# A change to a kernel

A Trainium2 kernel in Tile for eight cores. Each change is traced through the code before it is run; then its result is given, and at the end why.

## The inputs

From the reference program:

~~~python
D_MODEL = 1024
BATCH = 1
SEQ = 256
DEPTH = 1
SSM_EXPAND = 2
SSM_D_INNER = SSM_EXPAND * D_MODEL
SSM_HEAD_DIM = 64
SSM_HEADS = SSM_D_INNER // SSM_HEAD_DIM
SSM_GROUPS = 4
SSM_STATE = 128
SSM_CONV = 4
SSM_CHUNK = 128
SSM_CONV_DIM = SSM_D_INNER + 2 * SSM_GROUPS * SSM_STATE
ATT_HEADS = 16
ATT_HEAD_DIM = 64
ATT_WIDTH = ATT_HEADS * ATT_HEAD_DIM
IDX_HEADS = 8
IDX_HEAD_DIM = 64
TOPK_MAX = 256
Q_BLOCK = 128
NEG_INF = -1e30
MEM_LEN = 256
X_HEADS = 4
X_HEAD_DIM = D_MODEL // X_HEADS
MOE_GROUPS = 4
MOE_EXPERTS_PER_GROUP = 8
MOE_EXPERTS = MOE_GROUPS * MOE_EXPERTS_PER_GROUP
MOE_TOPK = 2
MOE_HIDDEN = 512
EPS = 1e-6
IN_SPLIT_SIZES = (SSM_D_INNER, SSM_CONV_DIM, SSM_HEADS,
                  ATT_WIDTH, ATT_HEAD_DIM, ATT_HEAD_DIM,
                  IDX_HEADS * IDX_HEAD_DIM, IDX_HEAD_DIM, IDX_HEADS,
                  D_MODEL, D_MODEL)
D_IN_PROJ = sum(IN_SPLIT_SIZES)
kernel_name = "hybrid_ssd_dsa_hmoe_block"
~~~

## The kernel

This version passes the check below. Parts that the changes do not touch are left out, as marked.

~~~python
import numpy as np
import ml_dtypes
import concourse.bass as bass
from concourse import mybir
import concourse.kernels.custom_comms.mesh as mesh
F32 = mybir.dt.float32
BF = mybir.dt.bfloat16
AF = mybir.ActivationFunctionType
ALU = mybir.AluOpType
AX = mybir.AxisListType
GROUPS = [list(range(8))]
CORES = ("core_a", "core_b", "hbm")
NEG = -1e30
# ... lines 14 to 20 stand in the diff
        "a_log": (None, CORES),
        "d_skip": (None, CORES),
        "w_e_gate": (None, CORES, None, None),
# ... lines 24 to 26 left out
def _consts():
# ... lines 28 to 36 left out
    cb = np.zeros((128, 1408), np.float32)
# ... lines 38 to 43 left out
    for i in range(2):
        for rh in range(2):
            a = i * 2 + rh
            for r4 in range(4):
                h = 2 * (4 * rh + r4) + i
                sl = np.float32(2.0) ** np.float32(-8.0 * (h + 1) / 16.0)
                hi = np.float32(bf(sl))
                mid = np.float32(bf(sl - hi))
                lo = np.float32(bf(sl - hi - mid))
# ... lines 53 to 59 left out
    hs = np.zeros((4, 256), np.float32)
    hb = np.zeros((128, 512), np.float32)
    for h in range(4):
# ... lines 63 to 74 stand in the diff
class _Act:
    ANY = (AF.Copy, AF.Identity, AF.Square, AF.Relu, AF.Abs)
    def __init__(self, tc, eng):
        self.tc, self.eng, self.load, self.users = tc, eng, None, []
        self.copy, self.dma_start = eng.copy, eng.dma_start
    def order(self, a, b, sync=False):
        kind = mybir.DependencyClass.Sync if sync else mybir.DependencyClass.NoSync
        self.tc.add_manual_dep(a, b.name, mybir.DependencyInfo(kind, mybir.DependencyReason.DATA), reason="order")
    def activation(self, out, in_, func, **kw):
        i = self.eng.activation(out, in_, func, **kw).ins
        if func not in self.ANY:
            if self.load is not None:
                self.order(i, self.load)
            self.users.append(i)
        return i
# ... lines 90 to 94 left out
def kernel(tc, ins, outs):
    nc = tc.nc
    V, T, G, S = nc.vector, nc.tensor, nc.gpsimd, nc.sync
    A = _Act(tc, nc.scalar)
    E = mybir.EngineType
    cf_np, cb_np, hs_np, own_np = _consts()
    cf_d = nc.inline_tensor(cf_np, "c_f32")
    cb_d = nc.inline_tensor(cb_np, "c_bf16")
# ... lines 103 to 108 left out
    with sbp as sp, rp as reg, psp as pp:
        def sb(shape, dt, name):
            return sp.tile(shape, dt, name=name)
        off = [0]
        def at(kb):
            off[0] = int(kb * 1024)
        def rsb(shape, dt, name):
            n = int(np.prod(shape[1:])) * mybir.dt.size(dt)
            n = (n + 31) // 32 * 32
            o = off[0]
            off[0] += n
            return reg.tile(shape, dt, name=name, offset=o)
        def bank(i, shape=(128, 512), dt=F32):
            return pp.tile(list(shape), dt, name="b%d" % i, tag="b%d" % i, bufs=1)
        def bc(ap, shape, axis):
            return ap.unsqueeze(axis).to_broadcast(shape)
        def rows(ap):
            return ap.rearrange("o (r c) -> (o r) c", c=128)
        def allgather(o, i, stream):
            mesh.tile_mesh_allgather_device(tc, o, i, "R p f -> S p R f", replica_groups=GROUPS, stream=stream)
        def alltoall(o, i, stream):
            mesh.tile_mesh_alltoall_device(tc, o, i, replica_groups=GROUPS, stream=stream)
        hist = []
        def bulk(o, i, depth=3):
            d = S.dma_start(out=o, in_=i)
            if len(hist) >= depth:
                tc.add_manual_dep(d.ins, hist[-depth].name, mybir.DependencyInfo(mybir.DependencyClass.Sync, mybir.DependencyReason.DATA),
                                  reason="bulk loads leave the rings short")
            hist.append(d.ins)
# ... lines 138 to 141 left out
        cb = sb([128, 1920], BF, "cb")
        gmx = sb([128, 8], BF, "gmx")
        cf = sb([128, 392], F32, "cf")
        S.dma_start(out=xbt[:, 0, :], in_=xv[:, 0, :])
        A.dma_start(out=cb[:, 0:128], in_=cb_d[:, 0:128])
        S.dma_start(out=xbt[:, 1, :], in_=xv[:, 1, :])
        A.dma_start(out=gmx[:], in_=ins["norm_mix"][:, :].rearrange("o (c p) -> p (o c)", p=128))
        A.dma_start(out=cf[:], in_=cf_d[:, :])
        pid = S.partition_id()
        grp = pid // 2
        A.table("natural_log_exp_and_others")
        w_in = ins["w_in"][0].rearrange("(k p) n -> p k n", p=128)
# ... lines 154 to 162 left out
        wg = rsb([128, 8, 256], BF, "wg")
        G.memset(wqd[:, :, 0:64], 0.0)
        S.dma_start(out=wkk[:, :, 0:64], in_=w_in[:, :, 6176:6240])
        S.dma_start(out=wkk[:, :, 64:128], in_=w_in[:, :, 6816:6880])
        S.dma_start(out=wv[:], in_=w_in[:, :, 6240:6304])
        S.dma_start(out=wqd[:, :, 64:128], in_=w_in[:, :, bass.ds(pid * 64 + 6304, 64)])
# ... lines 169 to 177 stand in the diff
        cwv = ins["conv_w"][0]
        crow = sb([4, 128], BF, "crow")
        prow = sb([42, 128], BF, "prow")
        G.memset(prow[:], 0.0)
        S.dma_start(out=cwr[0:2, :], in_=cwv[bass.ds(pid * 256, 256), :].rearrange("(r c) k -> r (c k)", c=128))
        S.dma_start(out=cwr[2:3, :], in_=cwv[bass.ds(grp * 128 + 2048, 128), :].rearrange("(r c) k -> r (c k)", c=128))
        S.dma_start(out=cwr[3:4, :], in_=cwv[bass.ds(grp * 128 + 2560, 128), :].rearrange("(r c) k -> r (c k)", c=128))
        S.dma_start(out=crow[0:2, :], in_=rows(ins["conv_b"][:, bass.ds(pid * 256, 256)]))
        S.dma_start(out=crow[2:3, :], in_=rows(ins["conv_b"][:, bass.ds(grp * 128 + 2048, 128)]))
        S.dma_start(out=crow[3:4, :], in_=rows(ins["conv_b"][:, bass.ds(grp * 128 + 2560, 128)]))
        S.dma_start(out=wxx[:], in_=w_in[:, :, bass.ds(pid * 256 + 2048, 256)])
        for i, n in enumerate(["norm_x", "norm_mem", "norm_moe"]):
            G.dma_start(out=prow[8 * i + 8:8 * i + 16, :], in_=rows(ins[n][:, :]))
        hp = sb([4, 3], BF, "hp")
# ... lines 192 to 207 stand in the diff
        at(24)
# ... lines 209 to 214 stand in the diff
        def wload(name, key):
            t = rsb([128, 8, 1024], BF, name)
            v = ins[key][0].rearrange("(k p) n -> p k n", p=128)
# ... lines 218 to 224 left out
        wr = sb([128, 8, 36], BF, "wr")
        G.dma_start(out=wr[:, :, 0:4], in_=ins["w_rg"][0].rearrange("(k p) n -> p k n", p=128))
        G.dma_start(out=wr[:, :, 4:36], in_=ins["w_re"][0].rearrange("(k p) n -> p k n", p=128))
# ... lines 228 to 248 stand in the diff
        one = sb([128, 1], F32, "one")
        V.memset(one[:], 1.0)
        lnq = sb([128, 1], F32, "lnq")
# ... lines 252 to 257 stand in the diff
        V.memset(warm[:], 0.0)
        wps = bank(0, (128, 256))
        for _ in range(28):
            T.matmul(wps[:], warm[:, 0:128], warm[:], start=True, stop=True)
        at(100)
# ... lines 263 to 268 stand in the diff
        gs = rsb([128, 384], F32, "gs")
        xdt = rsb([128, 2, 256], F32, "xdt")
        ee0 = off[0]
# ... lines 272 to 275 left out
        off[0] = ee0
        ees = [rsb([128, 384], F32, "ee%d" % i) for i in range(4)]
        thz = rsb([128, 2, 256], F32, "thz")
        y2 = rsb([128, 2, 256], F32, "y2")
        ysq = rsb([128, 2, 256], F32, "ysq")
        yh = rsb([128, 2, 2, 256], BF, "yh")
# ... lines 282 to 289 left out
        s3 = sb([128, 256], BF, "s3")
# ... lines 291 to 303 stand in the diff
        ssx = sb([128, 3], F32, "ssx")
        at(122)
# ... lines 306 to 316 left out
        for tb in range(2):
# ... lines 318 to 348 left out
        S.dma_start(out=kd[64:128, :], in_=kkn[0:64, :])
        G.memset(st[:], 0.0)
        G.memset(on4[:], 1.0)
# ... lines 352 to 371 stand in the diff
        alltoall(qir[:], qis[:].rearrange("p (s f) -> p s f", s=8), "q")
        V.tensor_copy(dtb[:], hp[:])
        A.activation(ea[:], dtb[:, 1:2], AF.Exp)
# ... lines 375 to 386 left out
        T.transpose(small[:, 256:298], prow[:], identb[0:42, 0:42])
        cw_ps = small[:, 320:340].rearrange("p (k b) -> p k b", k=5)
# ... lines 389 to 413 stand in the diff
        A.copy(s3[0:4, :], tm[32:36, :])
# ... lines 415 to 432 left out
        def topk(n):
            for _ in range(n):
                if tki[0] < 16:
                    r = tki[0] // 2
                    if tki[0] % 2 == 0:
                        V.max(m8[:, r, :], wk[:, r % 2, :])
                    else:
                        V.match_replace(wk[:, (r + 1) % 2, :], m8[:, r, :], wk[:, r % 2, :], -3e38)
# ... lines 441 to 449 stand in the diff
            A.activation(ee[:, 256:384], ep[:, 256:384], AF.Exp, bias=nacs[:, 1, h:h + 1])
        at(96)
        rl = rsb([128, 2, 256], F32, "rl")
        wk = rsb([32, 2, 256], F32, "wk")
# ... lines 454 to 470 left out
        for rh in range(2):
            T.matmul(ixp[:, rh, :], qir[64:128, 4 * rh:4 * rh + 4, :], kkn[64:128, :], start=True, stop=True)
        wst = bank(5, (128, 160))
        wtp = wst[:, 0:2]
        stp = wst[:, 32:160].rearrange("p (b f) -> p b f", b=2)
        for rh in range(2):
            T.matmul(wtp[:, rh:rh + 1], qir[32:33, 4 * rh:4 * rh + 4, :], onesf[32:33, 0:1], start=True, stop=True)
        for tb in range(2):
            T.transpose(stp[:, tb, :], st[:, 128 * tb:128 * tb + 128], identf[0:64, 0:64])
# ... lines 480 to 487 left out
        ip = bank(1, (32, 256))
        for rh in range(2):
            T.matmul(ip[:], selw[:, rh, :], rl[:, rh, :], start=(rh == 0), stop=(rh == 1))
        ctanh(0)
# ... lines 492 to 501 stand in the diff
        T.matmul(gp[:, 0:256], xact[:, 2, 0:128], xact[:, 3, :], start=True, stop=True)
        T.matmul(gp[:, 256:384], xact[:, 2, 128:256], xact[:, 3, 128:256], start=True, stop=True)
# ... lines 504 to 509 stand in the diff
        xtp = bank(3, (128, 2, 256))
        for tb in range(2):
# ... lines 512 to 524 stand in the diff
        A.activation(thz[:], zp[:], AF.Tanh, scale=0.5)
        yp = [bank(7, (128, 256)), bank(4, (128, 256))]
        def ypm(j):
            for i in range(2):
                h = 2 * j + i
                T.matmul(yp[j][64 * i:64 * i + 64, :], xdt[:, 0, 64 * h:64 * h + 64], ees[h][:, 0:256], start=True, stop=False)
# ... lines 531 to 541 stand in the diff
        blk(gpp[:, 0, :], wg, 0, 128)
        topk(2)
# ... lines 544 to 550 left out
        def y2b(j):
            V.scalar_tensor_tensor(yh[:, 1, j, :], y2[:, j, :], par[:, 40 + j:41 + j], yh[:, 0, j, :], ALU.mult, ALU.subtract)
        y2a(0)
# ... lines 554 to 592 stand in the diff
        prev = None
        for a in (0, 2, 1, 3):
            V.tensor_reduce(nms[a][:], aps[a], AX.X, ALU.max, negate=True)
            A.activation(pes[a][:], aps[a], AF.Exp, bias=nms[a][:], accum_out=sms[a][:])
            if prev is not None:
                V.reciprocal(sms[prev][:], sms[prev][:])
                V.tensor_scalar(pes[prev][:], pes[prev][:], sms[prev][:], None, ALU.mult)
# ... lines 600 to 646 stand in the diff
        H = [slice(0, 4), slice(4, 8)]
# ... lines 648 to 651 left out
        def proj(w, h, bk, pre=None):
# ... lines 653 to 665 left out
        def add_x1(p):
            T.matmul(p[:, :, 0, :], identf, x1[:].rearrange("p c t -> p (c t)"), start=False, stop=False)
        def psum2(o, p, s):
# ... lines 669 to 728 stand in the diff
            T.matmul(rcp[32 * h:32 * h + 32, :], xred[:], onesf[:, 0:1], start=True, stop=True, tile_position=(0, 32 * h))
# ... lines 730 to 741 left out
        for (kb, qb) in ((0, 0), (1, 0), (0, 1)):
            for db in range(2):
                for h in range(4):
# ... lines 745 to 750 stand in the diff
        at(141)
# ... lines 752 to 773 left out
        xop = proj(wxo, oxh, 1, add_x1)
        x2 = sb([128, 8, 32], F32, "x2")
        at(72)
        ta = rsb([128, 8, 256], BF, "ta")
        tt = rsb([128, 2, 1024], BF, "tt")
        xe = rsb([128, 8, 128], BF, "xe")
# ... lines 780 to 805 stand in the diff
        V.scalar_tensor_tensor(gk[:], lg[:, 0:4], gmx_[:], cf[0:32, 360:364], ALU.is_ge, ALU.mult)
# ... lines 807 to 828 left out
        V.scalar_tensor_tensor(sx[:], erp[:], 2e38, eex[:], ALU.is_gt, ALU.mult, accum_out=den[:])
        V.tensor_tensor(den[:], den[:], gsum[:], ALU.mult)
# ... lines 831 to 839 stand in the diff
            p = bank(5 + tb, (128, 1024), BF)
# ... lines 841 to 876 stand in the diff
                    for i in range(4):
# ... lines 878 to 883 stand in the diff
                V.tensor_reduce(cnt_i[:], rkp[0:1, 2, :], AX.X, ALU.max)
# ... lines 885 to 888 left out
            def gu(p, b, lo, n):
                for k in range(8):
# ... lines 891 to 906 stand in the diff
                    A.copy(hT[:, 0:2, :], p[:])
# ... lines 908 to 917 left out
            for c2 in range(4):
# ... lines 919 to 923 left out
                pv = p[:].rearrange("p c (s t) -> p c s t", s=8)
                if not first:
                    V.tensor_tensor(o, pv, o, ALU.add)
                elif c2 % 2 == 0:
                    last[1] = A.copy(o, pv).ins
# ... lines 929 to 934 stand in the diff
        with tc.If(cnt > CAP):
# ... lines 936 to 969 stand in the diff
~~~

## The check

Each version is built for the chip and then run in the instruction-level simulator with its race detector on. The run must end, and the outputs must be finite and agree with the reference within bounds. A version can fail by a data race, a semaphore race, a deadlock, NaN or inf, wrong values, a read of memory that it has not written, or a refusal by the build. The simulator fills memory that was never written with NaN and refuses most reads of bytes that still belong to an earlier tile. Tile gives a tile its slot at its first write; tiles of one tag take their slots in the order in which the code first writes them, while other ready work may be reordered; a deadlock over slots is found when the kernel is built.

## Change 1, to the kernel above

~~~diff
--- before.py
+++ after.py
@@ -14,7 +14,6 @@
 CAP = 32
 def input_shard_spec():
     return {
-        "mem": (None, CORES, None),
         "w_ssm_out": (None, CORES, None),
         "ssm_norm": (None, CORES),
         "dt_bias": (None, CORES),
@@ -63,12 +62,13 @@
         for r in (0, 32, 64):
             hb[r + h, h * 128:(h + 1) * 128] = 1.0
         hs[h, h * 64:(h + 1) * 64] = 0.5
-    own = np.zeros((8, 32, 516), np.float32)
+    own = np.zeros((8, 33, 517), np.float32)
+    own[:, 32, 516] = 1.0
     for c in range(8):
         tt = c * 32 + np.arange(32)
         nc_ = t[None, :] > tt[:, None]
-        own[c, :, 0:256] = np.where(nc_, NEG, 0.0)
-        own[c, :, 256:512] = nc_
+        own[c, 0:32, 0:256] = np.where(nc_, NEG, 0.0)
+        own[c, 0:32, 256:512] = nc_
         for e in range(4):
             own[c, 4 * c + e, 512 + e] = 1.0
     return cf, np.concatenate([cb, hb], 1).astype(bf), hs, own
@@ -169,9 +169,6 @@
         S.dma_start(out=wqd[:, :, 0:4], in_=w_in[:, :, bass.ds(pid * 4 + 5120, 4)])
         S.dma_start(out=wqd[:, :, 32:33], in_=w_in[:, :, bass.ds(pid + 6880, 1)])
         S.dma_start(out=wq[:], in_=w_in[:, :, bass.ds(pid * 128 + 5152, 128)])
-        mb_ = sb([128, 256], BF, "mb_")
-        for q in range(4):
-            S.dma_start(out=mb_[32 * q:32 * q + 32, :], in_=ins["mem"][0][:, 256 * q:256 * q + 256])
         S.dma_start(out=wB[:], in_=w_in[:, :, bass.ds(grp * 128 + 4096, 128)])
         S.dma_start(out=wC[:], in_=w_in[:, :, bass.ds(grp * 128 + 4608, 128)])
         cwr = sb([4, 512], BF, "cwr")
@@ -192,16 +189,21 @@
         for i, n in enumerate(["dt_bias", "a_log", "d_skip"]):
             G.dma_start(out=hp[:, i:i + 1], in_=ins[n][:, :].rearrange("o h -> h o"))
         G.dma_start(out=prow[32:40, :], in_=ins["norm_final"][:].rearrange("(r c) -> r c", c=128))
+        gfb = sb([128, 256], BF, "gfb")
+        for q in range(4):
+            G.dma_start(out=gfb[32 * q:32 * q + 32, :], in_=ins["norm_final"][256 * q:256 * q + 256].unsqueeze(0).to_broadcast([32, 256]))
         G.dma_start(out=prow[40:42, :], in_=rows(ins["ssm_norm"][:, :]))
         hs = sb([4, 256], F32, "hs")
         S.dma_start(out=hs[:], in_=hs_d[:, :])
-        S.dma_start(out=cb[:, 128:1920], in_=cb_d[:, 128:1920])
-        own = sb([32, 516], F32, "own")
+        S.dma_start(out=cb[:, 128:640], in_=cb_d[:, 128:640])
+        S.dma_start(out=cb[0:68, 1408:1920], in_=cb_d[0:68, 1408:1920])
+        own = sb([33, 517], F32, "own")
         S.dma_start(out=own[:], in_=own_d[bass.ds(pid, 1), :, :].rearrange("o p f -> (o p) f"))
         for k in range(0, 8, 4):
             bulk(wz[:, k:k + 4, :], w_in[:, k:k + 4, bass.ds(pid * 256, 256)])
-        bulk(wg[:, :, 0:128], w_in[:, :, bass.ds(pid * 128 + 6888, 128)])
-        bulk(wg[:, :, 128:256], w_in[:, :, bass.ds(pid * 128 + 7912, 128)])
+        for k in range(0, 8, 4):
+            bulk(wg[:, k:k + 4, :], w_in[:, k:k + 4, bass.ds(pid * 256 + 6888, 256)])
+        S.dma_start(out=cb[0:35, 640:1408], in_=cb_d[0:35, 640:1408])
         xb = sb([32, 1024], BF, "xb")
         S.dma_start(out=xb[:], in_=x_d[bass.ds(pid * 32, 32), :])
         w_xkv = ins["w_xkv"][0].rearrange("(k p) n -> p k n", p=128)
@@ -209,6 +211,9 @@
         wxkv = rsb([128, 8, 256], BF, "wxkv")
         bulk(wxkv[:, :, 0:128], w_xkv[:, :, bass.ds(pid * 128, 128)])
         bulk(wxkv[:, :, 128:256], w_xkv[:, :, bass.ds(pid * 128 + 1024, 128)])
+        mbt = sb([128, 2, 1024], BF, "mbt")
+        for b in range(2):
+            bulk(mbt[:, b, :], ins["mem"][0][128 * b:128 * b + 128, :])
         wso = rsb([128, 2, 1024], BF, "wso")
         for k in range(2):
             bulk(wso[:, k, :], ins["w_ssm_out"][0, 128 * k:128 * k + 128, :])
@@ -228,21 +233,20 @@
         rb = sb([1, 36], BF, "rb")
         G.dma_start(out=rb[:, 0:4], in_=ins["b_rg"][:, :])
         G.dma_start(out=rb[:, 4:36], in_=ins["b_re"][:, :])
-        we = {}
-        def eload(e, kb):
-            at(kb)
-            g = rsb([128, 8, 512], BF, "eg%d" % e)
-            u = rsb([128, 8, 512], BF, "eu%d" % e)
-            d = rsb([128, 4, 1024], BF, "ed%d" % e)
-            for t, n, k in ((g, "w_e_gate", 4), (u, "w_e_up", 4), (d, "w_e_down", 2)):
-                v = ins[n][0, e].rearrange("(k p) n -> p k n", p=128)
-                k //= 2
-                for j in range(4):
-                    bulk(t[:, j * k:j * k + k, :], v[:, j * k:j * k + k, :], 4)
-            we[e] = (g, u, d)
+        we = [[None] * 3 for _ in range(4)]
+        def eloads():
+            for kb, part in ((0, ((0, 0), (0, 1), (0, 2))), (96, ((0, 3), (1, 0), (1, 1))), (24, ((1, 2), (1, 3), (2, 0))), (48, ((2, 1), (2, 2), (2, 3)))):
+                at(kb)
+                for (b, e) in part:
+                    t = rsb([128, 4, 1024] if b == 2 else [128, 8, 512], BF, "we%d_%d" % (b, e))
+                    k = 1 if b == 2 else 2
+                    v = ins[("w_e_gate", "w_e_up", "w_e_down")[b]][0, e].rearrange("(k p) n -> p k n", p=128)
+                    for j in range(4):
+                        bulk(t[:, j * k:j * k + k, :], v[:, j * k:j * k + k, :], 4)
+                    we[e][b] = t
         identb, onesb, umat = cb[:, 0:128], cb[:, 128:256], cb[:, 256:384]
         maskneg = cb[:, 384:640]
-        hsb = cb[:, 1408:1920].rearrange("p (h m) -> p h m", h=4)
+        hsb = cb[0:68, 1408:1920].rearrange("p (h m) -> p h m", h=4)
         identf, onesf = cf[:, 0:128], cf[:, 128:256]
         eps = sb([128, 1], F32, "eps")
         V.memset(eps[:], 1e-6)
@@ -252,6 +256,8 @@
         V.memset(lnq[:], float(np.log(1.0 / 16.0)))
         lnh = sb([128, 1], F32, "lnh")
         V.memset(lnh[:], float(np.log(0.5)))
+        mhalf = sb([128, 2], F32, "mhalf")
+        V.memset(mhalf[:], -0.5)
         mk = sb([32, 8], F32, "mk")
         V.memset(mk[:], NEG)
         warm = sb([128, 256], BF, "warm")
@@ -263,6 +269,7 @@
         xg = rsb([128, 2, 8, 256], BF, "xg")
         xact = rsb([128, 4, 256], F32, "xact")
         cas4 = [rsb([128, 256], F32, "ca%d" % i) for i in range(4)]
+        wtmp = rsb([128, 4, 256], F32, "wtmp")
         at(120)
         ths4 = [rsb([128, 256], F32, "th%d" % i) for i in range(3)]
         ths4.append(ths4[0])
@@ -291,13 +298,17 @@
         sr = sb([64, 256], F32, "sr")
         tm = sb([64, 256], BF, "tm")
         ma0 = off[0]
-        ma = rsb([128, 8, 512], BF, "ma")
+        mT = rsb([128, 8, 256], BF, "mT")
+        smat = rsb([128, 2, 4, CAP], BF, "smat")
+        sw = rsb([128, 2, 4, CAP], BF, "sw")
+        swt = rsb([128, 256], BF, "swt")
+        hT = rsb([128, 4, 128], BF, "hT")
         kvr0 = off[0]
         kvr = rsb([128, 8, 1024], BF, "kvr")
         end = off[0]
         gsend = rsb([128, 8, 64], F32, "gsend")
         grecv = rsb([128, 8, 64], F32, "grecv")
-        sched = tc.manual_schedule(engines={E.PE, E.Activation, E.DVE, E.Pool})
+        sched = tc.manual_schedule(engines={E.PE, E.Activation, E.DVE})
         sched.__enter__()
         korder = [0, 4, 1, 5, 2, 6, 3, 7]
         gm = sb([128, 8], F32, "gm")
@@ -352,20 +363,10 @@
         G.memset(s3[:], 0.0)
         dtb = sb([4, 3], F32, "dtb")
         ea = sb([4, 1], F32, "ea")
-        ssm = sb([128, 2], F32, "ssm")
-        blkm = rsb([128, 128], F32, "blkm")
+        blkm = sb([128, 128], F32, "blkm")
         G.tensor_copy(blkm[:].rearrange("p (q t) -> p q t", q=4), bc(cf[:, 256:288], [128, 4, 32], 1))
-        mj = rsb([128, 256], BF, "mj")
-        A.activation(mj[:], mb_[:], AF.Square, accum_out=ssm[:, 0:1])
         pqd = bank(4, (128, 256))
         blk(pqd[:], wqd, 0, 128)
-        smc = bank(0, (128, 1))
-        T.matmul(smc[:], blkm[:], ssm[:, 0:1], start=True, stop=True)
-        A.activation(ssm[:, 1:2], smc[:], AF.Ln, bias=eps[:], scale=1.0 / 1024)
-        A.activation(ssm[:, 1:2], ssm[:, 1:2], AF.Exp, scale=-0.5)
-        dgm = rsb([128, 2, 128], BF, "dgm")
-        V.tensor_scalar(dgm[:, 0, :], identb, ssm[:, 1:2], None, ALU.mult)
-        V.scalar_tensor_tensor(dgm[:, 1, :], identb, ssm[:, 1:2], dgm[:, 0, :], ALU.mult, ALU.subtract)
         pq = bank(5, (128, 256))
         blk(pq[:], wq, 0, 128)
         A.copy(qis[:], pqd[:])
@@ -389,25 +390,27 @@
         for k in range(4):
             T.transpose(cw_ps[:, k, :], cwr[:].rearrange("r (c k) -> r k c", k=4)[:, k, :], identb[0:4, 0:4])
         T.transpose(cw_ps[:, 4, :], crow[:], identb[0:4, 0:4])
-        mps = bank(0, (128, 2, 128))
+        dp = bank(0, (128, 2))
         for j in range(2):
-            for h in range(2):
-                T.matmul(mps[:, j, :], mb_[:, 128 * j:128 * j + 128], dgm[:, h, :], start=(h == 0), stop=(h == 1))
+            T.matmul(dp[:, j:j + 1], hs[:, 128 * j:128 * j + 128], dtb[:, 2:3], start=True, stop=True)
         cw = sb([128, 5, 4], F32, "cw")
         V.tensor_scalar(cw[:], cw_ps, 0.5, None, ALU.mult)
         par = sb([128, 42], F32, "par")
         V.tensor_copy(par[:], small[:, 256:298])
+        dh = sb([128, 2], F32, "dh")
+        V.tensor_copy(dh[:], dp[:])
         g_x, g_mem, g_moe, g_fin = (par[:, 8 * i:8 * i + 8] for i in range(1, 5))
-        at(131)
-        mu = rsb([128, 8, 32], F32, "mu")
-        mo = rsb([128, 32, 2, 8], BF, "mo")
-        mov = mo[:].rearrange("p t h k -> p h k t")
-        mpv = mps[:].rearrange("p j (q t) -> p q j t", q=4)
-        gmb = bc(g_mem, [128, 8, 32], 2).rearrange("p (q j) t -> p q j t", j=2)
-        V.tensor_tensor(mov[:, 0].rearrange("p (q j) t -> p q j t", j=2), mpv, gmb, ALU.mult)
-        V.tensor_tensor(mu[:].rearrange("p (q j) t -> p q j t", j=2), mpv, gmb, ALU.mult)
-        G.tensor_tensor(mov[:, 1], mu[:], mov[:, 0], ALU.subtract)
-        allgather(ma[:], mo[:].rearrange("p t h k -> p (t h k)"), "mem")
+        off[0] = kvr0 + 8192
+        whl = rsb([128, 2, 8, 256], BF, "whl")
+        def wsplit(h):
+            ks = slice(4 * h, 4 * h + 4)
+            i = G.tensor_tensor(wtmp[:], wxkv[:, ks, :], bc(g_mem[:, ks], [128, 4, 256], 2), ALU.mult).ins
+            G.tensor_copy(whl[:, 0, ks, :], wtmp[:])
+            G.tensor_tensor(whl[:, 1, ks, :], wtmp[:], whl[:, 0, ks, :], ALU.subtract)
+            return i
+        wsplit(0)
+        mss = sb([128, 2], F32, "mss")
+        mrs = sb([128, 2], F32, "mrs")
         A.copy(s3[32:36, :], st[32:36, :])
         V.tensor_tensor(sr[32:36, :], st[32:36, :], s3[32:36, :], ALU.subtract)
         A.copy(tm[32:36, :], sr[32:36, :])
@@ -441,9 +444,9 @@
                     tki[0] += 1
         def epm(h):
             ep = bank((7, 4, 5, 2)[h], (128, 384))
-            T.matmul(ep[:, 0:256], hsb[:, h, :], s3[:], start=True, stop=False)
+            T.matmul(ep[:, 0:256], hsb[:, h, :], s3[0:68, :], start=True, stop=False)
             T.matmul(ep[:, 0:256], identb, maskneg, start=False, stop=True)
-            T.matmul(ep[:, 256:384], hsb[:, h, :], s3[:, 128:256], start=True, stop=False)
+            T.matmul(ep[:, 256:384], hsb[:, h, :], s3[0:68, 128:256], start=True, stop=False)
             T.matmul(ep[:, 256:384], identb, maskneg[:, 0:128], start=False, stop=True)
             ee = ees[h]
             A.activation(ee[:, 0:256], ep[:, 0:256], AF.Exp, bias=nacs[:, 0, h:h + 1])
@@ -492,10 +495,13 @@
         ctap(1)
         zp = bank(0, (128, 2, 256))
         blk(zp[:, 0, :], wz, 0, 128)
+        off[0] = kvr0
+        sqj = rsb([128, 1024], BF, "sqj")
+        A.activation(sqj[:], mbt[:, 0, :], AF.Square, accum_out=mss[:, 0:1])
         ctaps(1)
         ctanh(1)
         cfin(0)
-        V.tensor_tensor(wk[:, 0, :], ip[:], own[:, 0:256], ALU.add)
+        V.tensor_tensor(wk[:, 0, :], ip[:], own[0:32, 0:256], ALU.add)
         V.tensor_copy(dtt[:], stp[:, :, 0:4])
         epm(0)
         gp = bank(6, (128, 384))
@@ -504,6 +510,7 @@
         epm(1)
         topk(1)
         cfin(1)
+        topk(4)
         A.copy(gs[:], gp[:])
         epm(2)
         epm(3)
@@ -512,13 +519,19 @@
             for j in range(2):
                 T.transpose(xtp[:, tb, 128 * j:128 * j + 128], xact[:, j, 128 * tb:128 * tb + 128], identf)
         blk(zp[:, 1, :], wz, 128, 128)
-        topk(3)
         def em_(h, e):
-            e.tensor_tensor(ees[h][:], ees[h][:], gs[:], ALU.mult)
+            return e.tensor_tensor(ees[h][:], ees[h][:], gs[:], ALU.mult)
         em_(0, V)
         em_(2, G)
         em_(1, V)
-        em_(3, G)
+        em3 = em_(3, G)
+        A.order(wsplit(1), em3.ins)
+        A.activation(sqj[:], mbt[:, 1, :], AF.Square, accum_out=mss[:, 1:2])
+        G.tensor_scalar(mss[:], mss[:], 1.0 / 1024, 1e-6, ALU.mult, ALU.add)
+        G.tensor_tensor(mrs[:], mss[:], mhalf[:], ALU.pow)
+        dgm = sb([128, 2, 128], F32, "dgm")
+        for b in range(2):
+            G.tensor_scalar(dgm[:, b, :], identf, mrs[:, b:b + 1], None, ALU.mult)
         for tb in range(2):
             V.tensor_tensor(xdt[:, tb].rearrange("p (h d) -> p h d", h=4), xtp[:, tb].rearrange("p (h d) -> p h d", h=4),
                             bc(dtt[:, tb, :], [128, 4, 64], 2), ALU.mult)
@@ -531,11 +544,6 @@
             for i in range(2):
                 h = 2 * j + i
                 T.matmul(yp[j][64 * i:64 * i + 64, 128:256], xdt[:, 1, 64 * h:64 * h + 64], ees[h][:, 256:384], start=False, stop=True)
-        dp = bank(1, (128, 2))
-        for j in range(2):
-            T.matmul(dp[:, j:j + 1], hs[:, 128 * j:128 * j + 128], dtb[:, 2:3], start=True, stop=True)
-        dh = sb([128, 2], F32, "dh")
-        V.tensor_copy(dh[:], dp[:])
         ypm(0)
         ypm(1)
         gpp = bank(5, (128, 2, 256))
@@ -554,39 +562,46 @@
         y2a(1)
         y2b(0)
         y2b(1)
-        at(122)
-        ysend = rsb([128, 8, 288], F32, "ysend")
-        at(108)
-        yrecv = rsb([128, 8, 288], F32, "yrecv")
-        ysv = ysend[:].rearrange("p s (c t) -> p s c t", c=9)
-        sp_ = bank(1, (128, 256))
-        for c2 in range(4):
-            p = bank((6, 2, 3, 0)[c2], (128, 2, 256))
-            for i in range(2):
-                c = 2 * c2 + i
-                for (j, h) in ((0, 0), (1, 0), (0, 1), (1, 1)):
-                    T.matmul(p[:, i, :], wso[:, j, 128 * c:128 * c + 128], yh[:, h, j, :], start=(j == 0 and h == 0), stop=(j == 1 and h == 1))
-            o = ysv[:, :, 2 * c2:2 * c2 + 2, :].rearrange("p s c t -> p c s t")
-            pv = p[:].rearrange("p c (s t) -> p c s t", s=8)
-            A.copy(o, pv)
-            if c2 == 0:
-                for j in range(2):
-                    T.matmul(sp_[:], onesf, ysq[:, j, :], start=(j == 0), stop=(j == 1))
-                A.copy(ysv[:, :, 8, :], sp_[:].rearrange("p (s t) -> p s t", s=8))
-        alltoall(yrecv[:], ysend[:], "y")
-        topk(16)
-        V.scalar_tensor_tensor(cb[0:32, 1152:1408], wk[:, 0, :], -2e38, own[:, 256:512], ALU.is_gt, ALU.max)
-        off[0] = kvr0
-        pes = [rsb([128, 256], F32, "pe%d" % a) for a in range(4)]
-        pts = rsb([128, 2, 2, 256], F32, "pts")
-        prs = [bank(6, (128, 2, 256)), bank(2, (128, 2, 256))]
+        prs = [bank(2, (128, 2, 256)), bank(0, (128, 2, 256))]
         aps = [prs[a // 2][:, a % 2, :] for a in range(4)]
         for a in range(4):
             i, rh = a // 2, a % 2
             kk = kkn[0:64, :] if i == 0 else kd[64:128, :]
             T.matmul(aps[a], qr[64 * i:64 * i + 64, 4 * rh:4 * rh + 4, :], kk, start=(rh == 0), stop=False)
-        for a in range(4):
-            T.matmul(aps[a], cb[:, 640 + 128 * a:768 + 128 * a], cb[:, 1152:1408], start=False, stop=(a % 2 == 1))
+        at(122)
+        ysd = [rsb([128, 8, 160], F32, "ysd0"), rsb([128, 8, 128], F32, "ysd1")]
+        at(108)
+        yrv = [rsb([128, 8, 160], F32, "yrv0"), rsb([128, 8, 128], F32, "yrv1")]
+        topk(16)
+        V.scalar_tensor_tensor(cb[0:32, 1152:1408], wk[:, 0, :], -2e38, own[0:32, 256:512], ALU.is_gt, ALU.max)
+        sp_ = bank(1, (128, 256))
+        for c2 in range(4):
+            p = bank((6, 3)[c2 % 2], (128, 2, 256))
+            for i in range(2):
+                c = 2 * c2 + i
+                for (j, h) in ((0, 0), (1, 0), (0, 1), (1, 1)):
+                    T.matmul(p[:, i, :], wso[:, j, 128 * c:128 * c + 128], yh[:, h, j, :], start=(j == 0 and h == 0), stop=(j == 1 and h == 1))
+            ysv = ysd[c2 // 2][:].rearrange("p s (c t) -> p s c t", t=32)
+            c0 = 2 * (c2 % 2)
+            A.copy(ysv[:, :, c0:c0 + 2, :].rearrange("p s c t -> p c s t"), p[:].rearrange("p c (s t) -> p c s t", s=8))
+            if c2 == 0:
+                for j in range(2):
+                    T.matmul(sp_[:], onesf, ysq[:, j, :], start=(j == 0), stop=(j == 1))
+                A.copy(ysv[:, :, 4, :], sp_[:].rearrange("p (s t) -> p s t", s=8))
+            if c2 == 1:
+                alltoall(yrv[0][:], ysd[0][:], "ya")
+            if c2 == 2:
+                for a in range(4):
+                    T.matmul(aps[a], cb[0:35, 640 + 128 * a:768 + 128 * a], cb[0:35, 1152:1408], start=False, stop=(a % 2 == 1))
+        alltoall(yrv[1][:], ysd[1][:], "yb")
+        off[0] = kvr0
+        pes = [rsb([128, 256], F32, "pe%d" % a) for a in range(4)]
+        pts = rsb([128, 2, 2, 256], F32, "pts")
+        mtp = [bank(7, (128, 4, 256), BF), bank(4, (128, 4, 256), BF)]
+        for h in range(2):
+            for c in range(4 * h, 4 * h + 4):
+                for b in range(2):
+                    T.transpose(mtp[h][:, c % 4, 128 * b:128 * b + 128], mbt[:, b, 128 * c:128 * c + 128], identb)
         blk(gpp[:, 1, :], wg, 128, 128)
         nms = [sb([128, 1], F32, "nm%d" % a) for a in range(4)]
         sms = [sb([128, 1], F32, "sm%d" % a) for a in range(4)]
@@ -600,47 +615,63 @@
             prev = a
         V.reciprocal(sms[3][:], sms[3][:])
         V.tensor_scalar(pes[3][:], pes[3][:], sms[3][:], None, ALU.mult)
+        for h in range(2):
+            V.tensor_copy(mT[:, 4 * h:4 * h + 4, :], mtp[h][:])
         A.activation(gsend[:].rearrange("p s (j t) -> p j s t", j=2), gpp[:].rearrange("p j (s t) -> p j s t", s=8), AF.Tanh, scale=0.5)
         alltoall(grecv[:], gsend[:], "g")
         A.table("natural_log_exp_and_others")
-        mav = ma[:].rearrange("p r (t h k) -> p h k (r t)", h=2, k=8)
         at(139)
         kvs = rsb([128, 1024], BF, "kvs")
+        rbm = rsb([128, 256], F32, "rbm")
+        kf = rsb([128, 256], F32, "kf")
         kvs_v = kvs[:, 512:1024].rearrange("p (h m d) -> p h m d", h=2, m=2)
-        kp = bank(7, (128, 256))
-        vp = bank(4, (128, 2, 128))
-        def memk(hs_):
-            for h in hs_:
+        kp = bank(6, (128, 256))
+        vps_ = [bank(3, (128, 128)), bank(7, (128, 128))]
+        def memk():
+            for h in range(2):
                 for k in range(8):
-                    T.matmul(kp[:], wxkv[:, k, 0:128], mav[:, h, k], start=(k == 0 and h == 0), stop=(k == 7 and h == 1))
+                    T.matmul(kp[:], whl[:, h, k, 0:128], mT[:, k, :], start=(k == 0 and h == 0), stop=(k == 7 and h == 1))
         def memv(m):
             for k in range(8):
                 for h in range(2):
-                    T.matmul(vp[:, m, :], mav[:, h, k, 128 * m:128 * m + 128], wxkv[:, k, 128:256], start=(k == 0 and h == 0), stop=(k == 7 and h == 1))
-        pT = [bank(3, (128, 2, 256)), bank(0, (128, 2, 256))]
+                    T.matmul(vps_[m][:], mT[:, k, 128 * m:128 * m + 128], whl[:, h, k, 128:256], start=(k == 0 and h == 0), stop=(k == 7 and h == 1))
+        def vevac(m):
+            A.activation(kvs_v[:, 0, m, :], vps_[m][:], AF.Copy, scale=mrs[:, m:m + 1])
+            V.scalar_tensor_tensor(kvs_v[:, 1, m, :], vps_[m][:], mrs[:, m:m + 1], kvs_v[:, 0, m, :], ALU.mult, ALU.subtract)
+        pT = [bank(4, (128, 2, 256)), bank(2, (128, 2, 256))]
         def ptr(a):
             for tb in range(2):
                 T.transpose(pT[a // 2][:, tb, 128 * (a % 2):128 * (a % 2) + 128], pes[a][:, 128 * tb:128 * tb + 128], identf)
-        op = bank(1, (128, 256))
+        op = bank(5, (128, 256))
         def opm(i):
             for tb in range(2):
                 T.matmul(op[64 * i:64 * i + 64, :], vt[:, tb, :], pts[:, i, tb, :], start=(tb == 0), stop=(tb == 1))
-        memk([0])
+        rbp = bank(1, (128, 256))
+        for b in range(2):
+            T.matmul(rbp[:, 128 * b:128 * b + 128], onesf, dgm[:, b, :], start=True, stop=True)
         ptr(0)
         ptr(1)
         A.copy(pts[:, 0], pT[0][:])
-        memk([1])
         ptr(2)
         ptr(3)
-        V.tensor_copy(pts[:, 1], pT[1][:])
-        A.copy(kvs[:, 0:256], kp[:])
+        A.copy(pts[:, 1], pT[1][:])
+        A.copy(rbm[:], rbp[:])
+        memk()
         opm(0)
         opm(1)
+        yr = sb([128, 9, 32], F32, "yr")
+        yrf = yr[:].rearrange("p c t -> p (c t)")
+        lr = sb([128, 32], F32, "lr")
+        pre = sb([128, 8, 32], F32, "pre")
+        V.tensor_reduce(yr[:, 8, :], yrv[0][:].rearrange("p r f -> p f r")[:, 128:160, :], AX.X, ALU.add)
+        for c in range(2):
+            V.tensor_reduce(yrf[:, 64 * c:64 * c + 64], yrv[0][:].rearrange("p r f -> p f r")[:, 64 * c:64 * c + 64, :], AX.X, ALU.add)
         memv(0)
         at(131)
         def hl(name):
             return rsb([128, 8, 2, 32], BF, name)
         oh, mh, hh, qh, oxh, th_ = (hl(n) for n in ("oh", "mh", "hh", "qh", "oxh", "th_"))
+        at(124)
         tq = rsb([128, 8, 32], F32, "tq")
         mx = rsb([128, 8, 32], F32, "mx")
         uu = rsb([128, 8, 32], F32, "uu")
@@ -669,60 +700,60 @@
             V.tensor_reduce(o[:, s], p[:, s].rearrange("p c h t -> p c t h"), AX.X, ALU.add)
         def lohalf(h, src, s):
             V.tensor_tensor(h[:, s, 1], src[:, s], h[:, s, 0], ALU.subtract)
-        def resid(p, dst, g, h):
+        def warmup(n, bk):
+            w = bank(bk, (128, 256))
+            for _ in range(n):
+                T.matmul(w[:], warm[:, 0:128], warm[:], start=True, stop=True)
+        def resid(p, dst, g, hi, lo, send=None):
             def gm_(s):
                 V.tensor_tensor(uu[:, s], dst[:, s], bc(g[:, s], [128, 4, 32], 2), ALU.mult)
-                A.copy(h[:, s, 0], uu[:, s])
+                A.copy(hi[:, s], uu[:, s])
             psum2(dst, p, H[0])
             gm_(H[0])
             psum2(dst, p, H[1])
             gm_(H[1])
-            lohalf(h, uu, H[0])
-            lohalf(h, uu, H[1])
+            if send is not None:
+                send()
             sq = sb([128, 8, 32], F32, "n_sq")
             A.activation(sq[:], dst[:], AF.Square)
+            for s in H:
+                V.tensor_tensor(lo[:, s], uu[:, s], hi[:, s], ALU.subtract)
             red = sb([128, 32], F32, "n_red")
             V.tensor_reduce(red[:], sq[:].rearrange("p c t -> p t c"), AX.X, ALU.add)
             return red
-        V.tensor_tensor(kvs[:, 256:512], kp[:], kvs[:, 0:256], ALU.subtract)
-        grv = grecv[:].rearrange("p c (j t) -> p j c t", j=2)
-        yr = sb([128, 9, 32], F32, "yr")
-        yrv = yrecv[:].rearrange("p r f -> p f r")
-        lr = sb([128, 32], F32, "lr")
-        pre = sb([128, 8, 32], F32, "pre")
-        rbias = bank(5, (32, 36))
-        T.matmul(rbias[:], onesb[0:1, 0:32], rb[:], start=True, stop=True)
-        rbs = sb([32, 36], F32, "rbs")
+        g0 = grecv[:, 0:4, :].rearrange("p r (j t) -> p (r j) t", j=2)
+        g1 = grecv[:, 4:8, :].rearrange("p r (j t) -> p (r j) t", j=2)
         yap = proj(wao, oh, 0)
-        for c in (8, 0, 2, 4, 6):
-            w = 32 if c == 8 else 64
-            V.tensor_reduce(yr[:].rearrange("p c t -> p (c t)")[:, 32 * c:32 * c + w], yrv[:, 32 * c:32 * c + w, :], AX.X, ALU.add)
-            if c == 8:
-                A.activation(lr[:], yr[:, 8, :], AF.Ln, bias=eps[:], scale=1.0 / 2048)
-                A.activation(lr[:], lr[:], AF.Exp, scale=-0.5, bias=lnh[:])
-        V.scalar_tensor_tensor(pre[:], grv[:, 0], 1.0, yr[:, 0:8, :], ALU.add, ALU.mult)
+        A.activation(lr[:], yr[:, 8, :], AF.Ln, bias=eps[:], scale=1.0 / 2048)
+        A.activation(lr[:], lr[:], AF.Exp, scale=-0.5, bias=lnh[:])
+        V.tensor_tensor(kf[:], kp[:], rbm[:], ALU.mult)
+        A.copy(kvs[:, 0:256], kf[:])
+        for c in range(2):
+            V.tensor_reduce(yrf[:, 128 + 64 * c:192 + 64 * c], yrv[1][:].rearrange("p r f -> p f r")[:, 64 * c:64 * c + 64, :], AX.X, ALU.add)
+        V.scalar_tensor_tensor(pre[:], g0, 1.0, yr[:, 0:8, :], ALU.add, ALU.mult)
         V.tensor_tensor(pre[:], pre[:], bc(lr[:], [128, 8, 32], 1), ALU.mult)
+        memv(1)
         def mix1(s):
             psum2(tq, yap, s)
-            V.scalar_tensor_tensor(tq[:, s], grv[:, 1, s], 1.0, tq[:, s], ALU.add, ALU.mult)
+            V.scalar_tensor_tensor(tq[:, s], g1[:, s], 1.0, tq[:, s], ALU.add, ALU.mult)
             V.tensor_tensor(mx[:, s], tq[:, s], pre[:, s], ALU.add)
             A.copy(mh[:, s, 0], mx[:, s])
         mix1(H[0])
         mix1(H[1])
         lohalf(mh, mx, H[0])
         lohalf(mh, mx, H[1])
-        memv(1)
+        rbias = bank(5, (32, 36))
+        T.matmul(rbias[:], onesb[0:1, 0:32], rb[:], start=True, stop=True)
+        rbs = sb([32, 36], F32, "rbs")
+        V.tensor_tensor(kvs[:, 256:512], kf[:], kvs[:, 0:256], ALU.subtract)
+        vevac(0)
+        vevac(1)
         A.copy(rbs[:], rbias[:])
-        A.copy(kvs_v[:, 0], vp[:])
+        allgather(kvr[:], kvs[:], "xkv")
         x1 = sb([128, 8, 32], F32, "x1")
         mp = proj(wmo, mh, 2, add_x)
-        V.tensor_tensor(kvs_v[:, 1], vp[:], kvs_v[:, 0], ALU.subtract)
-        allgather(kvr[:], kvs[:], "xkv")
-        eload(0, 0)
-        eload(1, 96)
-        eload(2, 24)
-        eload(3, 48)
-        xred = resid(mp, x1, g_x, hh)
+        eloads()
+        xred = resid(mp, x1, g_x, hh[:, :, 0], hh[:, :, 1])
         qp = proj(wxq, hh, 3)
         rcp = bank(4, (128, 1))
         for h in range(4):
@@ -745,6 +776,7 @@
                     T.matmul(scp[32 * h:32 * h + 32, :], qh[:, 2 * h + db, qb, :], kvx[:, 2 * h + db, kb, :], start=(n == 0), stop=(n == 5),
                              tile_position=(0, 32 * h))
                 n += 1
+        warmup(8, 6)
         nm = sb([128, 1], F32, "nmx")
         V.tensor_reduce(nm[:], scp[:], AX.X, ALU.max, negate=True)
         V.tensor_tensor(nm[:], nm[:], xcol[:], ALU.mult)
@@ -780,26 +812,25 @@
         ysb = rsb([128, 1024], BF, "ysb")
         esend = rsb([128, 8, 8, 32], BF, "esend")
         erecv = rsb([128, 8, 256], BF, "erecv")
-        tred = resid(xop, x2, g_moe, th_)
+        tn = sb([128, 32, 8], BF, "tn")
+        tnv = tn[:].rearrange("p t k -> p k t")
+        tred = resid(xop, x2, g_moe, tnv, th_[:, :, 1], lambda: allgather(ta[:], tn[:].rearrange("p t k -> p (t k)"), "t"))
         lp = bank(2, (32, 36))
         for h in range(2):
             for k in range(8):
-                T.matmul(lp[:], th_[:, k, h, :], wr[:, k, :], start=(h == 0 and k == 0), stop=(h == 1 and k == 7))
+                T.matmul(lp[:], th_[:, k, 1, :] if h else tn[:, :, k], wr[:, k, :], start=(h == 0 and k == 0), stop=(h == 1 and k == 7))
         rcp2 = bank(3, (32, 1))
         T.matmul(rcp2[:], tred[:], onesf[:, 0:1], start=True, stop=True)
-        trp_ = bank(4, (128, 32))
-        T.matmul(trp_[:], onesf, tred[:], start=True, stop=True)
+        trp_ = bank(4, (33, 32))
+        T.matmul(trp_[:], onesf[:, 0:33], tred[:], start=True, stop=True)
         rcol = sb([32, 1], F32, "rcol")
         A.activation(rcol[:], rcp2[:], AF.Ln, bias=eps[0:32, :], scale=1.0 / 1024)
         A.activation(rcol[:], rcol[:], AF.Exp, scale=-0.5)
-        trs = sb([128, 32], F32, "trs")
-        A.activation(trs[:], trp_[:], AF.Ln, bias=eps[:], scale=1.0 / 1024)
-        A.activation(trs[:], trs[:], AF.Exp, scale=-0.5)
+        combT = sb([33, 32], F32, "combT")
+        A.activation(combT[32:33, :], trp_[32:33, :], AF.Ln, bias=eps[32:33, :], scale=1.0 / 1024)
+        A.activation(combT[32:33, :], combT[32:33, :], AF.Exp, scale=-0.5)
         lg = sb([32, 36], F32, "lg")
         V.scalar_tensor_tensor(lg[:], lp[:], rcol[:], rbs[:], ALU.mult, ALU.add)
-        tn = sb([128, 32, 8], BF, "tn")
-        G.tensor_tensor(tn[:].rearrange("p t k -> p k t"), uu[:], bc(trs[:], [128, 8, 32], 1), ALU.mult)
-        allgather(ta[:], tn[:].rearrange("p t k -> p (t k)"), "t")
         gmx_ = sb([32, 1], F32, "gmx_")
         V.tensor_reduce(gmx_[:], lg[:, 0:4], AX.X, ALU.max)
         gk = sb([32, 4], F32, "gk")
@@ -831,9 +862,8 @@
         V.reciprocal(den[:], den[:])
         comb = sb([32, 32], F32, "comb")
         V.tensor_scalar(comb[:], sx[:], den[:], None, ALU.mult)
-        combT = sb([32, 32], F32, "combT")
-        V.transpose(combT[:], comb[:])
-        ca_ = sb([32, 8, 32], F32, "ca_")
+        V.transpose(combT[0:32, :], comb[:])
+        ca_ = sb([33, 8, 32], F32, "ca_")
         allgather(ca_[:], combT[:], "c")
         tav = ta[:].rearrange("p r (t k) -> p k (r t)", k=8)
         for tb in range(2):
@@ -841,36 +871,38 @@
             for k in range(8):
                 T.transpose(p[:, 128 * k:128 * k + 128], tav[:, k, 128 * tb:128 * tb + 128], identb)
             A.copy(tt[:, tb, :], p[:])
-        cp = bank(7, (128, 2, 4))
+        warmup(10, 1)
+        cp = bank(7, (128, 2, 5))
         for tb in range(2):
-            T.matmul(cp[:, tb, :], ca_[:, 4 * tb:4 * tb + 4, :], own[:, 512:516], start=True, stop=True)
+            T.matmul(cp[:, tb, :], ca_[:, 4 * tb:4 * tb + 4, :], own[:, 512:517], start=True, stop=True)
         sel = sb([128, 2, 4], BF, "sel")
-        V.tensor_scalar(sel[:], cp[:], 0.0, None, ALU.is_gt)
+        V.tensor_scalar(sel[:], cp[:, :, 0:4], 0.0, None, ALU.is_gt)
         rkp = bank(0, (128, 3, 4))
         T.matmul(rkp[:, 0, :], umat, sel[:, 0, :], start=True, stop=True)
         T.matmul(rkp[:, 1, :], umat, sel[:, 1, :], start=True, stop=False)
         T.matmul(rkp[:, 1, :], onesb, sel[:, 0, :], start=False, stop=True)
         T.matmul(rkp[:, 2, :], onesb, sel[:, 0, :], start=True, stop=False)
         T.matmul(rkp[:, 2, :], onesb, sel[:, 1, :], start=False, stop=True)
-        cwt = sb([128, 2, 4], F32, "cwt")
+        cwt = sb([128, 2, 5], F32, "cwt")
         V.tensor_copy(cwt[:], cp[:])
         rk = sb([128, 2, 4], F32, "rk")
-        V.tensor_scalar(rk[:], cwt[:], 0.0, 1000.0, ALU.is_le, ALU.mult)
+        V.tensor_scalar(rk[:], cwt[:, :, 0:4], 0.0, 1000.0, ALU.is_le, ALU.mult)
         V.tensor_tensor(rk[:], rk[:], rkp[:, 0:2, :], ALU.add)
+        rhl = sb([128, 2, 2], BF, "rhl")
+        rsl = sb([128, 1], F32, "rsl")
         off[0] = ma0
-        smat = rsb([128, 2, 4, CAP], BF, "smat")
-        sw = rsb([128, 2, 4, CAP], BF, "sw")
-        swt = rsb([128, 256], BF, "swt")
         hg = rsb([128, 512], F32, "hg")
         hbt = rsb([128, 512], BF, "hbt")
-        hT = rsb([128, 4, 128], BF, "hT")
         cnt_i = sb([1, 1], mybir.dt.int32, "cnt_i")
         last = [None, None, None]
         def moe_pass(first):
             for tb in range(2):
                 V.tensor_tensor(smat[:, tb], bc(cf[:, 288:288 + CAP], [128, 4, CAP], 1), bc(rk[:, tb], [128, 4, CAP], 2), ALU.is_equal)
             for tb in range(2):
-                (G if first else V).tensor_tensor(sw[:, tb], smat[:, tb], bc(cwt[:, tb], [128, 4, CAP], 2), ALU.mult)
+                (G if first else V).tensor_tensor(sw[:, tb], smat[:, tb], bc(cwt[:, tb, 0:4], [128, 4, CAP], 2), ALU.mult)
+            if first:
+                V.tensor_copy(rhl[:, 0, :], cwt[:, :, 4])
+                V.tensor_tensor(rhl[:, 1, :], cwt[:, :, 4], rhl[:, 0, :], ALU.subtract)
             xps = [bank(1, (128, 4, 128)), bank(2, (128, 4, 128))]
             for half in range(2):
                 for tb in range(2):
@@ -878,6 +910,10 @@
                         c = 4 * half + i
                         T.matmul(xps[half][:, i, :], tt[:, tb, 128 * c:128 * c + 128], smat[:, tb].rearrange("p e s -> p (e s)"),
                                  start=(tb == 0 and i == 0), stop=(tb == 1 and i == 3))
+            rsp = bank(4, (128, 1))
+            for tb in range(2):
+                for h in range(2):
+                    T.matmul(rsp[:], smat[:, tb].rearrange("p e s -> p (e s)"), rhl[:, h, tb:tb + 1], start=(tb == 0 and h == 0), stop=(tb == 1 and h == 1))
             A.copy(xe[:, 0:4, :], xps[0][:])
             V.tensor_copy(xe[:, 4:8, :], xps[1][:])
             if first:
@@ -891,16 +927,17 @@
                     for e in range(4):
                         T.matmul(p[CAP * e:CAP * e + CAP, :], xe[:, k, CAP * e:CAP * e + CAP], we[e][b][:, k, lo:lo + n], start=(k == 0), stop=(k == 7),
                                  tile_position=(0, CAP * e))
-            gps = bank(4)
+            A.copy(rsl[:], rsp[:])
+            gps = bank(0)
             gu(gps[:], 0, 0, 512)
-            A.activation(hg[:], gps[:], AF.Silu)
+            A.activation(hg[:], gps[:], AF.Silu, scale=rsl[:])
             ups = [bank(5, (128, 256)), bank(6, (128, 256))]
             for i in range(2):
                 gu(ups[i][:], 1, 256 * i, 256)
-                V.tensor_tensor(hbt[:, 256 * i:256 * i + 256], hg[:, 256 * i:256 * i + 256], ups[i][:], ALU.mult)
+                V.scalar_tensor_tensor(hbt[:, 256 * i:256 * i + 256], ups[i][:], rsl[:], hg[:, 256 * i:256 * i + 256], ALU.mult, ALU.mult)
             yps = [bank(1), bank(2)]
             for i in range(2):
-                p = bank((7, 0)[i], (128, 2, 128), BF)
+                p = bank((3, 4)[i], (128, 2, 128), BF)
                 for j in range(2):
                     T.transpose(p[:, j, :], hbt[:, 128 * (2 * i + j):128 * (2 * i + j) + 128], identb)
                 if i == 0:
@@ -929,6 +966,10 @@
                 else:
                     last[2] = V.tensor_copy(o, pv).ins
         moe_pass(True)
+        fin = bank(7, (128, 256))
+        for c in range(8):
+            q, j = c // 2, c % 2
+            T.matmul(fin[32 * q:32 * q + 32, 128 * j:128 * j + 128], x2[:, c, :], identf, start=(j == 0), stop=False, tile_position=(0, 32 * q))
         sched.__exit__(None, None, None)
         with tc.issue_after(last[0]), tc.issue_after(last[1]), tc.issue_after(last[2]):
             cnt = nc.values_load(cnt_i[0:1, 0:1], engines=[E.PE, E.Activation, E.DVE], min_val=0, max_val=256)
@@ -936,34 +977,31 @@
             for _ in range(256 // CAP - 1):
                 V.tensor_scalar(rk[:], rk[:], -float(CAP), None, ALU.add)
                 moe_pass(False)
-        sched = tc.manual_schedule(engines={E.PE, E.Activation, E.DVE, E.Pool})
+        sched = tc.manual_schedule(engines={E.PE, E.Activation, E.DVE})
         sched.__enter__()
         A.table("natural_log_exp_and_others")
         alltoall(erecv[:], esend[:].rearrange("p s c t -> p s (c t)"), "e")
-        ep_ = bank(7, (128, 8, 32))
-        epf = ep_[:].rearrange("p c t -> p (c t)")
-        T.matmul(epf, identf, x2[:].rearrange("p c t -> p (c t)"), start=True, stop=False)
-        for r in range(8):
-            T.matmul(epf, identb, erecv[:, r, :], start=False, stop=(r == 7))
-        fo = sb([128, 8, 32], BF, "fo")
-        V.tensor_tensor(fo[:], ep_[:], bc(g_fin, [128, 8, 32], 2), ALU.mult)
-        fsq = sb([128, 8, 32], F32, "n_sq")
-        A.activation(fsq[:], ep_[:], AF.Square)
-        fp = bank(0, (32, 1024), BF)
-        for k in range(8):
-            T.transpose(fp[:, 128 * k:128 * k + 128], fo[:, k, :], identb)
-        frp = bank(1, (32, 1))
-        for k in range(8):
-            T.matmul(frp[:], fsq[:, k, :], onesf[:, 0:1], start=(k == 0), stop=(k == 7))
-        frc = sb([32, 1], F32, "frc")
-        A.activation(frc[:], frp[:], AF.Ln, bias=eps[0:32, :], scale=1.0 / 1024)
+        for j in range(2):
+            for r in range(8):
+                for q in range(4):
+                    c = 2 * q + j
+                    T.matmul(fin[32 * q:32 * q + 32, 128 * j:128 * j + 128], erecv[:, r, 32 * c:32 * c + 32], identb, start=False, stop=(r == 7 and j == 1),
+                             tile_position=(0, 32 * q))
+        off[0] = ma0
+        fj = rsb([128, 256], F32, "fj")
+        fs = rsb([128, 256], BF, "fs")
+        fss = sb([128, 1], F32, "fss")
+        A.activation(fj[:], fin[:], AF.Square, accum_out=fss[:])
+        frp = bank(1, (128, 1))
+        T.matmul(frp[:], blkm[:], fss[:], start=True, stop=True)
+        frc = sb([128, 1], F32, "frc")
+        A.activation(frc[:], frp[:], AF.Ln, bias=eps[:], scale=1.0 / 1024)
         A.activation(frc[:], frc[:], AF.Exp, scale=-0.5)
-        off[0] = ma0
-        fs = rsb([32, 1024], BF, "fs")
-        A.activation(fs[:, 0:512], fp[:, 0:512], AF.Copy, scale=frc[:])
-        V.tensor_scalar(fs[:, 512:1024], fp[:, 512:1024], frc[:], None, ALU.mult)
+        V.scalar_tensor_tensor(fs[:], fin[:], frc[:], gfb[:], ALU.mult, ALU.mult)
         off[0] = kvr0
-        fr = rsb([32, 8, 1024], BF, "fr")
+        fr = rsb([128, 8, 256], BF, "fr")
         allgather(fr[:], fs[:], "o")
         sched.__exit__(None, None, None)
-        S.dma_start(out=out[0].rearrange("(r t) c -> t r c", t=32), in_=fr[:])
+        ov = out[0].rearrange("(r t) (q c) -> q t r c", t=32, q=4)
+        for q in range(4):
+            (S if q % 2 == 0 else nc.scalar).dma_start(out=ov[q], in_=fr[32 * q:32 * q + 32])
~~~

### Trace

1. The diff in order.
   - Inputs and constants: `mem` leaves the shard spec, `own` becomes [33, 517], and `mb_` becomes `mbt` (128 tokens per block).
   - Loads: `gfb` is added, the `cb` loads are cut to rows 0:68 and 0:35, and `wg` is loaded as 256 adjacent columns. `eload` becomes `eloads`.
   - Regions: `wtmp`, `mT`, `smat`, `sw`, `swt`, `hT`, `whl`, `sqj`, `rbm` and `kf` are placed, and `tq` moves to 124.
   - Schedule: `E.Pool` leaves the manual schedule.
   - Memory K/V: the mesh gather "mem" goes, and its norm now scales the results.
   - SSM: the y alltoall splits into "ya" and "yb", and `prs` moves to banks 2 and 0.
   - MoE: unnormalised tokens are gathered, and the scale rides on row 32 of `combT`.
   - Output: it accumulates in `fin`, bank 7.

2. Are the unloaded `cb` rows ever read? `hsb` is `cb[0:68, 1408:1920]`, and its constants sit at `r + h` for r in (0, 32, 64), so the last row is 67. It meets `s3[0:68, :]`, which the memset covers. Columns 128:640 arrive on all partitions and hold `onesb`, `umat` and `maskneg`. Columns 640:1408 arrive on rows 0:35, and the matmul takes `cb[0:35, ...]` on both sides. VectorE rewrites rows 0:32 of 1152:1408. No unloaded row is read. The nonzero rows of 640:1408 are set in left-out lines.

3. Does the new `wg` load still give both gates? The splits before the gates sum to 2048+3072+32+1024+64+64+512+64+8 = 6888, and the second gate starts at 7912 = 6888+1024. Core 0 loads chunks 0 and 1, core 3 chunks 6 and 7, and core 4 starts at 7912. In `g0`, `(r j)` for r = 0..3 gives chunks 0..7; `g1` takes r = 4..7. The mapping agrees.

4. Region bytes. `at(100)`: `xg` 8192, `xact` 4096, `cas4` 4096, `wtmp` 4096 ends exactly at 120 KiB. `yrv` covers 108 to 117 KiB and is first written by the exchange after `wsplit(1)`, the last user of `wtmp`. `mT` 4096 plus 512, 512, 512 and 1024 puts `kvr0` at `ma0`+6656. `whl` takes `kvr0`+8192 to +16384. `pes` and `pts` take the first 8192, and `sqj` uses 2048 there before them. `kvr` covers both, and its allgather follows `memv(1)`. Later `hg` and `hbt` use 3072 bytes from `ma0`, below `smat`. `tq`, `mx` and `uu` at 124 to 127 KiB lie over `ysd`; their writes come after the sums of `yrv`, so waiting for the sends to release the bytes forms no cycle. The `sb` total is not formable, since lines are left out; `mbt` adds 4096 bytes.

5. Is the memory algebra equal? `whl` holds hi and lo of w times `g_mem`, and `mT` holds raw bf16 memory, so `kp` lacks only the token factor. `dgm` is diagonal in `mrs`; `onesf` times it puts that factor on every partition, and `kf` multiplies by `rbm`. For V the token is the partition, so `mrs[:, m:m + 1]` is right. `mss` receives both Square sums before GpSimd scales it and raises it to -0.5. All these Pool operands are SBUF, so the PSUM skill's ban on GpSimd is kept.

6. Does freeing Pool from the fixed order break anything? `wsplit(0)` and `wsplit(1)` share `wtmp`, and every access goes through tiles. The manual edge `A.order(wsplit(1), em3.ins)` makes the later multiply follow `em_(3)`, which is already earlier in the code, so it points backwards only.

7. Banks up to the projections. `prs` on 2 and 0 follows the exp of `epm(3)` and the reads of `zp`. `c2` alternates 6 and 3 after `gs` and `xdt` are taken. `mtp` on 7 and 4 follows `y2a`. `ptr(0)` writes bank 4, which waits for the copy into `mT`; VectorE reaches that copy after the `pes` divisions, which need only banks 2 and 0. `kp` 6, `vps_` 3 and 7, `op` 5 and `rbp` 1 each follow their old tile's last read. `mp` on 2 follows the copy of `pT[1]`; `qp` on 3 follows `vevac(0)`. No cycle appears.

8. The y split: `ysd0` has five 32-column chunks, chunk 4 being the square sum; "ya" leaves after c2 = 1, when chunks 0 to 3 are written. `yrv[0]` columns 128:160 go to `yr[:, 8]`, 0:128 to `yrf` 0:128, and `yrv[1]` to 128:256. All nine chunks are written before `pre`.

9. MoE scale: `trp_` row 32 is Ln and Exp on ScalarE into `combT[32:33]`, while VectorE transposes into rows 0:32. All 33 rows are written before the gather. `own[32, 516] = 1` is the only new nonzero, so `cp[:, :, 4]` is the token's factor and columns 0:4 are unaffected. `rhl` carries hi and lo, `rsp` picks it per slot, and `rsl` scales the Silu input and the up product. An empty slot gets zero, not NaN. `rsp` on bank 4 is copied before the transposes reuse 3 and 4; `rkp` on bank 0 is reduced to `cnt_i` before `gps`.

10. `fin` stays open in bank 7 across the `If`. The first matmul of each quadrant has `start=(j == 0)`; the PSUM skill says this clears the whole bank for that quadrant, so j = 1 without start overwrites its clear columns, and later matmuls add. Quadrants are independent. Printed lines of `moe_pass` use 0 to 6; the bank line of the `c2` loop is left out. `cp` in bank 7 is read by `sel` and `cwt` before.

11. Output: row 32q+t holds columns 256q on. `blkm` adds the four quadrants of one t, and `gfb` holds the same 256 columns per q. `fr` goes out through `q t r c`, matching.

12. No fault is found on the printed lines. The riskiest access is `fin` held open across the conditional, closed by `p = bank((3, 4)[i], ...)` taking the pass off bank 7. What remains is space and the left-out banks, so a pass is the likelier forecast.

Verdict before the run: it passes the check (chance of passing: 70 in 100).

### Result

The version passed the check.

## Why change 1 passed

A near version deadlocked:

~~~text
concourse.bass_interp.DeadlockException: Deadlock detected!
Tile yrv0_790 (needed by I-828, InstRemoteDMABroadcastHostgenTriggerAnt from custom_comms/mesh.py::135) is waiting for a slot of tag 'offset=110592 bytes=5120 bufs=1 align_bytes=32' of pool 'rg' (bufs=1); live tiles on the bytes of that tag's free slots: xact_267.
Tile sqj_655 (needed by I-656, InstActivation from kernel.py::84) is waiting for a slot of tag 'offset=102400 bytes=2048 bufs=1 align_bytes=32' of pool 'rg' (bufs=1); live tiles on the bytes of that tag's free slots: xg_266.
[cut]
~~~

From that version to this one:

~~~diff
--- before.py
+++ after.py
@@ -391,8 +391,13 @@
             T.transpose(cw_ps[:, k, :], cwr[:].rearrange("r (c k) -> r k c", k=4)[:, k, :], identb[0:4, 0:4])
         T.transpose(cw_ps[:, 4, :], crow[:], identb[0:4, 0:4])
+        dp = bank(0, (128, 2))
+        for j in range(2):
+            T.matmul(dp[:, j:j + 1], hs[:, 128 * j:128 * j + 128], dtb[:, 2:3], start=True, stop=True)
         cw = sb([128, 5, 4], F32, "cw")
         V.tensor_scalar(cw[:], cw_ps, 0.5, None, ALU.mult)
         par = sb([128, 42], F32, "par")
         V.tensor_copy(par[:], small[:, 256:298])
+        dh = sb([128, 2], F32, "dh")
+        V.tensor_copy(dh[:], dp[:])
         g_x, g_mem, g_moe, g_fin = (par[:, 8 * i:8 * i + 8] for i in range(1, 5))
         off[0] = kvr0 + 8192
@@ -471,7 +476,4 @@
         wst = bank(5, (128, 160))
         wtp = wst[:, 0:2]
-        dp = wst[:, 2:4]
-        for j in range(2):
-            T.matmul(dp[:, j:j + 1], hs[:, 128 * j:128 * j + 128], dtb[:, 2:3], start=True, stop=True)
         stp = wst[:, 32:160].rearrange("p (b f) -> p b f", b=2)
         for rh in range(2):
@@ -494,4 +496,5 @@
         zp = bank(0, (128, 2, 256))
         blk(zp[:, 0, :], wz, 0, 128)
+        off[0] = kvr0
         sqj = rsb([128, 1024], BF, "sqj")
         A.activation(sqj[:], mbt[:, 0, :], AF.Square, accum_out=mss[:, 0:1])
@@ -501,6 +504,4 @@
         V.tensor_tensor(wk[:, 0, :], ip[:], own[0:32, 0:256], ALU.add)
         V.tensor_copy(dtt[:], stp[:, :, 0:4])
-        dh = sb([128, 2], F32, "dh")
-        V.tensor_copy(dh[:], dp)
         epm(0)
         gp = bank(6, (128, 384))
@@ -529,5 +530,5 @@
         G.tensor_scalar(mss[:], mss[:], 1.0 / 1024, 1e-6, ALU.mult, ALU.add)
         G.tensor_tensor(mrs[:], mss[:], mhalf[:], ALU.pow)
-        dgm = rsb([128, 2, 128], F32, "dgm")
+        dgm = sb([128, 2, 128], F32, "dgm")
         for b in range(2):
             G.tensor_scalar(dgm[:, b, :], identf, mrs[:, b:b + 1], None, ALU.mult)
~~~

The easiest place to break was the slot of `sqj`. `off[0] = kvr0` now places it in the first 2048 bytes from `kvr0`, later used by the first two tiles of `pes`, below `whl`.

In the near version that line is absent, so the offset still runs on from `at(96)`. `rl` and `wk` take 2048 bytes each, and 98304 + 4096 = 102400, the offset in the message. That is also the start of `xg`, placed at `at(100)`, and the message names `xg_266` as the live tile.

The deciding rule comes from the message: a tile's first write waits until live tiles on its bytes are released. ScalarE, whose order is fixed by `manual_schedule`, stops at `A.activation(sqj[:], mbt[:, 0, :], ...)`, before `ctanh(1)` and `A.copy(gs[:], gp[:])`. The likely cycle, with the bodies of `blk` and `ctanh` not printed, is that TensorE cannot reach later readers of `xg` such as `blk(zp[:, 1, :], wz, 128, 128)`, because transposes of `xact` before them need the tanh results. `yrv0` waiting on `xact_267` is likely a consequence.

`dgm` would have followed `sqj` at 104448, also inside `xg`; it now comes from `sb`. The printed part of the message does not name it. The `dp` move is not tied to the message either.

On a chip. No chip run of this version is shown, and a pass in the simulator leaves that open.

The trace in hindsight. The forecast was right, but its deciding step 12 named `fin` as the riskiest access; the near version broke on the slot of `sqj`. Step 4 states the correct place, "`sqj` uses 2048 there before them", without asking what ScalarE would wait for at that first write. Step 7 clears cycles over PSUM banks only. The recount agrees: 6656 bytes from `ma0` to `kvr0`, 120 KiB after `wtmp`, 9216 bytes for the two `yrv`, and gates at 6888 and 7912. Steps 2, 4 and 10 left open the constants, the `sb` total and the bank of the `c2` loop; the pass settles these for the build and simulator.

To carry over. When a scratch tile is placed by a running offset, compute its byte address and check that every live tile there can be released without any later instruction of the engine that makes the scratch tile's first write, above all where that engine's order is fixed by a manual schedule.
